# A change to a kernel

A Trainium2 kernel in raw Bass. Each change is traced through the code before it is run; then its result is given, and at the end why.

## The inputs

From the reference program:

~~~python
D_MODEL = 1024
BATCH = 1
SEQ = 2048
DEPTH = 1
CHUNK = 64
N_META = 16
Q_BLOCK = 128
MIX_WIDTH = D_MODEL
EPS = 1e-6
NEG = -1e30
DA_HEADS = 4
DA_WIDTH = MIX_WIDTH // 2
DA_V_DIM = DA_WIDTH // DA_HEADS
DA_HEAD_DIM = DA_V_DIM // 2
DA_QK = DA_HEADS * 2 * DA_HEAD_DIM
MLA_HEADS = 4
MLA_WIDTH = MIX_WIDTH - DA_WIDTH
MLA_V = MLA_WIDTH // MLA_HEADS
MLA_NOPE = 128
MLA_ROPE = 64
MLA_Q_RANK = D_MODEL // 4
MLA_KV_RANK = D_MODEL // 8
ROPE_THETA = 10000.0
IN_SIZES = (DA_QK, DA_QK, DA_WIDTH, MLA_Q_RANK, MLA_KV_RANK, MLA_ROPE)
IN_WIDTH = sum(IN_SIZES)
IN_SPLITS = tuple(int(s) for s in np.cumsum(IN_SIZES)[:-1])
D_FF = 4 * D_MODEL
kernel_name = "hymba_diffattn_mla_sandwich_block"
_drawn_inputs = setup_inputs
def setup_inputs(seed: int = 0) -> dict:
    key = jax.random.key(seed)
    ks = jax.random.split(key, 24)
    f32 = jnp.float32
    def nrm(k, shape, scale):
        return jax.random.normal(k, shape, f32) * scale
    def gain(k, shape):
        return 1.0 + 0.02 * jax.random.normal(k, shape, f32)
    return {
        "x": nrm(ks[0], (BATCH, SEQ, D_MODEL), 1.0),
        "meta_tokens": nrm(ks[1], (N_META, D_MODEL), 1.0),
        "g_attn_pre": gain(ks[2], (DEPTH, D_MODEL)),
        "w_in": nrm(ks[3], (DEPTH, D_MODEL, IN_WIDTH), D_MODEL ** -0.5),
        "da_lambda_q1": nrm(ks[4], (DEPTH, DA_HEAD_DIM), 0.1),
        "da_lambda_k1": nrm(ks[5], (DEPTH, DA_HEAD_DIM), 0.1),
        "da_lambda_q2": nrm(ks[6], (DEPTH, DA_HEAD_DIM), 0.1),
        "da_lambda_k2": nrm(ks[7], (DEPTH, DA_HEAD_DIM), 0.1),
        "g_da_sub": gain(ks[8], (DEPTH, DA_V_DIM)),
        "g_mla_q": gain(ks[9], (DEPTH, MLA_Q_RANK)),
        "w_mla_q_up": nrm(ks[10], (DEPTH, MLA_Q_RANK, MLA_HEADS * (MLA_NOPE + MLA_ROPE)), MLA_Q_RANK ** -0.5),
        "g_mla_kv": gain(ks[11], (DEPTH, MLA_KV_RANK)),
        "w_mla_kv_up": nrm(ks[12], (DEPTH, MLA_KV_RANK, MLA_HEADS * (MLA_NOPE + MLA_V)), MLA_KV_RANK ** -0.5),
        "w_o": nrm(ks[13], (DEPTH, MIX_WIDTH, D_MODEL), MIX_WIDTH ** -0.5),
        "g_attn_post": gain(ks[14], (DEPTH, D_MODEL)),
        "g_mlp_pre": gain(ks[15], (DEPTH, D_MODEL)),
        "w_ff1": nrm(ks[16], (DEPTH, D_MODEL, D_FF), D_MODEL ** -0.5),
        "w_ff2": nrm(ks[17], (DEPTH, D_FF, D_MODEL), D_FF ** -0.5),
        "g_mlp_post": gain(ks[18], (DEPTH, D_MODEL)),
    }
def setup_inputs(seed=0):
    import zlib
    import numpy as np
    out = dict(_drawn_inputs(seed))
    spreads = {}
    factors = {'g_da_sub': 26.389,
     'g_mla_q': 8.0,
     'g_mla_kv': 8.0,
     'g_attn_post': 10.396,
     'g_mlp_pre': 38.593,
     'g_mlp_post': 62.882,
     'da_lambda_k1': 4.626,
     'da_lambda_q2': 4.882}
    for name, (base, spread) in spreads.items():
        noise = np.random.default_rng([zlib.crc32(name.encode()), seed]).standard_normal(out[name].shape)
        drawn = base * np.exp(spread * noise) if base else spread * noise
        out[name] = __import__('jax').numpy.asarray(drawn.astype(out[name].dtype))
    for name, factor in factors.items():
        out[name] = (out[name] * factor).astype(out[name].dtype)
    return out
~~~

## The kernel

This version passes the check below. Parts that the changes do not touch are left out, as marked.

~~~python
import math
from contextlib import ExitStack
import numpy as np
import concourse.bass as bass
from concourse import mybir
F32 = mybir.dt.float32
F32R = mybir.dt.float32r
ALU = mybir.AluOpType
ACT = mybir.ActivationFunctionType
AX = mybir.AxisListType
P = 128
D = 1024
SEQ = 2048
META = 16
L = SEQ + META
CHUNK = 64
NT = SEQ // P
KD = D // P
# ... lines 19 to 21 left out
DA_H, DA_HD, DA_V = 4, 64, 128
# ... lines 23 to 50 left out
class Memory:
    def __init__(self, nc, ctx, used):
        self.nc, self.ctx, self.used, self.sems = nc, ctx, used, []
        ctx.callback(self.close)
# ... lines 55 to 58 left out
    def ps(self, name, cols=512):
        return self.ctx.enter_context(self.nc.psum_tensor(name, [P, cols], F32))
# ... lines 61 to 69 left out
class Projection:
    def __init__(self, mem):
        self.w_hi, self.w_lo = (mem.sb(f"w_{s}", [P, 2, KD * P], F32R) for s in ("hi", "lo"))
        self.o_hi, self.o_lo = (mem.sb(f"o_{s}", [P, L], F32R) for s in ("hi", "lo"))
        self.stored = [mem.sem(f"qk_stored{q}") for q in range(len(EVEN_CHUNKS))]
        self.w_hi_ready, self.w_lo_ready = mem.sem("cv_w_hi_ready"), mem.sem("cv_w_lo_ready")
# ... lines 76 to 78 left out
def in_proj(nc, io, scr, u_hi, u_lo, ident, g_col, eps, cv_w, up, shared):
    NM, NQ, FIRST, STEP = 2 * DA_W // P, len(EVEN_CHUNKS), 2, 2
# ... lines 81 to 83 left out
    w_hi, w_lo, o_hi, o_lo, stored = shared.w_hi, shared.w_lo, shared.o_hi, shared.o_lo, shared.stored
    with ExitStack() as ctx:
        mem = Memory(nc, ctx, io.used)
# ... lines 87 to 95 left out
        ps = [mem.ps(f"qk_ps{q}") for q in range(NQ - 1)] + [pt[0][:, 0:512]]
        const_loaded, eps_ready = mem.sem("ni_const_loaded"), mem.sem("ni_eps_ready")
# ... lines 98 to 102 left out
        w_gained, w_hi_ready, w_lo_ready = (mem.sem(f"qk_w_{s}") for s in ("gained", "hi_ready", "lo_ready"))
# ... lines 104 to 114 left out
        with nc.Block() as block:
# ... lines 116 to 292 left out
            def _(pe):
# ... lines 294 to 308 left out
                def product(m, u):
                    pe.wait_ge(w_lo_ready, m + 1)
                    for q, (c0, n) in enumerate(EVEN_CHUNKS):
                        if isinstance(m, int) and m == FIRST:
                            pe.wait_ge(lo_ready, NQ * FIRST - (1 if q == 0 else 0))
                        else:
                            pe.wait_ge(lo_ready, NQ * (m - 1) + q + 1)
                        sums(ps[q], u, c0, n)
# ... lines 317 to 339 left out
def cv_proj(nc, io, scr, u_hi, u_lo, ident, g_col, eps, cv_w, up, shared):
    W = CV_W
    NP = 4
    with ExitStack() as ctx:
        mem = Memory(nc, ctx, io.used)
        w_hi = [shared.w_hi, mem.sb("cv_w_hi", [P, 2, KD * P], F32R)]
        w_lo = [shared.w_lo, mem.sb("cv_w_lo", [P, 2, KD * P], F32R)]
# ... lines 347 to 355 left out
        ps = [mem.ps(f"cv_ps{i}") for i in range(2)]
        pt = [mem.ps(f"cv_pt{i}") for i in range(2)]
        w_loaded, w_gained = mem.sem("cv_w_loaded"), mem.sem("cv_w_gained")
        w_hi_ready, w_lo_ready = shared.w_hi_ready, shared.w_lo_ready
# ... lines 360 to 368 left out
        with nc.Block() as block:
# ... lines 370 to 507 left out
            def _(pe):
                def product(m):
                    c0, rows = TILES[m % N]
                    if m >= N + 2:
                        pe.wait_ge(v_copied, m - 1 - N)
                    elif m >= 2:
                        pe.wait_ge(cn_ready, m - 1)
                    for k in range(KD):
                        if m % N == 0 and k % KP == 0:
                            pe.wait_ge(w_lo_ready, NP * (m // N) + k // KP + 1)
                        for i, (a, w) in enumerate(((u_hi, w_hi), (u_hi, w_lo), (u_lo, w_hi))):
                            t = pe.matmul(ps[m % 2][0:rows, :], a[:, k, c0:c0 + rows], quarter_of(w, k // KP)[:, k % KP],
                                          start=(k == 0 and i == 0), stop=(k == KD - 1 and i == 2))
                        if m == N - 1 and k % KP == KP - 1 and k < KD - 1:
                            t.then_inc(w_read, 1)
                    t.then_inc(sums_ready, 1)
# ... lines 524 to 541 left out
WQ = NQF + 2 * NR
# ... lines 543 to 558 left out
        to = up.q_raw[:, k]
# ... lines 560 to 572 left out
def mla_up(nc, io, scr, ident, up, ahead):
    KQ = QR // P
    NPC = SEQ // 512
    with ExitStack() as ctx:
        mem = Memory(nc, ctx, io.used)
# ... lines 578 to 587 left out
        w_hi = mem.sb("mu_w_hi", [P, KQ, WQ], F32R)
        w_lo = mem.sb("mu_w_lo", [P, KQ, WQ], F32R)
        trig = mem.sb("mu_trig", [P, 2, SEQ])
        rot = mem.sb("mu_rot", [P, 2, 2, 512])
        NB = 8
        ps = [mem.ps(f"mu_ps{i}") for i in range(NB)]
# ... lines 594 to 612 left out
        bank, first_banks = 0, []
# ... lines 614 to 625 left out
        def cols(piece):
# ... lines 627 to 639 left out
        with nc.Block() as block:
# ... lines 641 to 678 left out
            def _(act):
                act.wait_ge(up.gained, KQ)
                act.activation(w_hi[:, :, NQF:WQ], q_raw[:, :, NQF:WQ], ACT.Copy).then_inc(rope_w_hi, 1)
                for i, (kind, *_) in enumerate(jobs):
                    if i in WO_AT:
                        part = WO_AT[i]
                        act.wait_ge(wo_loaded, 16 * part + 16)
                        if part:
                            act.preload_act_table_set("natural_log_exp_and_others")
                            act.wait_ge(sums_ready, jobs.index(("vo", 1, 1)) + 1)
# ... lines 689 to 697 left out
            def _(dve):
                dve.wait_ge(rope_w_hi, 1)
                dve.tensor_tensor(w_lo[:, :, NQF:WQ], q_raw[:, :, NQF:WQ], f32(w_hi[:, :, NQF:WQ]), ALU.subtract).then_inc(rope_w_lo, 1)
                for i, (kind, *args) in enumerate(jobs):
# ... lines 702 to 704 left out
                    if kind in ("turn", "fold"):
                        hi, lo = folded(i)
                        dve.wait_ge(fold_hi_ready, folds.index(i) + 1)
                        dve.tensor_tensor(lo, at(i)[:, :], f32(hi), ALU.subtract).then_inc(taken["dve"], 1)
                    elif kind == "rope":
# ... lines 710 to 714 left out
                        for part in range(2):
                            dve.tensor_tensor(rot[:, r % 2, part], ps[(first_banks[i] + part) % NB][:, :],
                                              trig[:, part, cols(args[0])], ALU.mult).then_inc(rot_ready, 1)
# ... lines 718 to 722 left out
            def _(pe):
# ... lines 724 to 728 left out
                def made(job):
                    pe.wait_ge(taken["dve"], taken_by[jobs.index(job)])
                for i, (kind, *args) in enumerate(jobs):
# ... lines 732 to 748 left out
                    elif kind == "vo":
                        h, half = args
# ... lines 751 to 795 left out
def load_q(sp, scr, ahead, h, g):
    for j, src in enumerate((scr.qk_hi, scr.qk_lo)):
        sp.dma_start(f32(ahead.q[64 * j:64 * j + 64, g % 2]),
                     by_component(src, h, slice(META + 512 * g, META + 512 * g + 512))).then_inc(ahead.q_loaded[g % 2], 16)
def load_first_head(sp, io, scr, ahead, g):
    c0, n = KEY_PIECES[g]
    cols, back_cols = slice(c0, c0 + n), slice(L - c0 - n, L - c0)
    if g < 2:
        load_q(sp, scr, ahead, 0, g)
    for j, src in enumerate((scr.qk_hi, scr.qk_lo)):
        for half in range(2):
            sp.dma_start(f32(ahead.keys[half * 64:half * 64 + 64, j::2, cols]),
                         by_component(src, DA_H, cols)).then_inc(ahead.start_loaded[g], 16)
    sp.dma_start(ahead.bias[:, back_cols], io.bias[0, :, back_cols]).then_inc(ahead.start_loaded[g], 16)
def load_latent_q(sp, scr, ahead, h, pair, u, g):
    cols, q_raw = slice(512 * g, 512 * g + 512), f32(ahead.q[:, g % 2])
    sp.dma_start(q_raw[:, 0], flat(scr.mq[ds(h, 1), :, cols])).then_inc(ahead.latent_q_loaded[g % 2], 16)
    for half in range(2):
        sp.dma_start(q_raw[64 * half:64 * half + 64, 1],
                     flat(scr.mqr[ds(pair, 1), u * 64:u * 64 + 64, cols])).then_inc(ahead.latent_q_loaded[g % 2], 16)
class LatentStart:
    def __init__(self, nc, mem, ctx, da_ctx):
        right = lambda ctx, name, shape, dt=F32: aligned(nc, ctx, name, shape, dt, side="right")
        self.o_out = right(ctx, "o_out", [P, 2, 512])
        with ExitStack() as place:
            self.second = right(place, "da_second", [P, 2, L])
        self.qs = right(ctx, "ml_qs", [P, 2, 3, 512], F32R)
        right(da_ctx, "da_second_rest", [P, 2 * L + -2 * L % P - 6 * 512])
        self.q_hi_ready, self.q_split = mem.sem("ml_q_hi_ready"), mem.sem("ml_q_split")
def attention(nc, io, scr, ident, ahead, latent):
    H = DA_H
# ... lines 827 to 829 left out
    with ExitStack() as ctx:
        mem = Memory(nc, ctx, io.used)
# ... lines 832 to 848 left out
        NSB = 4
        ps_s = [mem.ps(f"da_ps_s{i}") for i in range(NSB)]
# ... lines 851 to 940 left out
            return [("product" if t < tiles_of(g) else "out", b, g) + ((t,) if t < tiles_of(g) else ())
                    for b, g in groups for t in range(tiles_of(g) + 1)]
# ... lines 943 to 958 left out
        def first_tile(g, t):
            return max(0, t - 1 - 4 * g)
# ... lines 961 to 967 left out
        with nc.Block() as block:
            @block.sync
            def _(sp):
                def load_keys(h, u):
                    for j, src in enumerate((scr.qk_hi, scr.qk_lo)):
                        for half in range(2):
                            sp.dma_start(f32(keys[u][half * 64:half * 64 + 64, j::2, :]),
                                         by_component(src, h + DA_H, slice(0, L))).then_inc(keys_loaded[u], 16)
# ... lines 976 to 981 left out
                def load_v(h, g):
                    cols = ds(h * P, P)
                    sp.dma_start(v[:, 4 * g:4 * g + 4, :],
                                 scr.v[META + 512 * g:META + 512 * g + 512, cols].rearrange("(t p) n -> p t n", p=P)).then_inc(v_loaded[g], 16)
                    if g == 0:
                        sp.dma_start(v_meta[:, :], scr.v[0:META, cols]).then_inc(v_loaded[g], 16)
# ... lines 988 to 992 left out
                def head(h, pair, u):
                    first, last = isinstance(h, int) and h == 0, isinstance(h, int) and h == H - 1
# ... lines 995 to 1139 left out
            def _(pe):
# ... lines 1141 to 1156 left out
                def turn(h, g, t, u, **at):
# ... lines 1158 to 1162 left out
                    elif not (isinstance(h, int) and h == 0):
                        pe.wait_ge(copied, NKT * (h - 1) + last_user(n, NTB) + 1)
                    for b in range(first_tile(g, t), 4):
                        m = pe.transpose(ps_t[n % NTB][0:rows_of, P * b:P * b + P], row(4 * g + b, u)[:, k0:k0 + rows_of], ident[:, :])
                    m.then_inc(pT_ready, 1)
                def product(h, g, t, **at):
                    n, rows_of = kt_base[g] + t, key_cols(t)[1]
                    pe.wait_ge(copied, NKT * h + n + 1)
                    if t == 0:
                        pe.wait_ge(v_loaded[0], 32 * (h + 1))
                        if not (isinstance(h, int) and h == 0 and g == 0):
                            pe.wait_ge(o_copied, NG * h + g)
                    elif t % 4 == 1 and t > 1:
                        pe.wait_ge(v_loaded[t // 4], 16 * (h + 1))
                    c0 = P * first_tile(g, t)
                    pe.matmul(ps_o[:, c0:512], v_meta[:, :] if t == 0 else v[:, t - 1], pT[0:rows_of, n % NPT, c0:512],
# ... lines 1179 to 1185 stand in the diff
        self.qs, self.o_out = latent.qs, latent.o_out
        self.q_hi_ready, self.q_split = latent.q_hi_ready, latent.q_split
        self.y = self.v_raw[:, 0:2 * KD].rearrange("p (u k) t -> p u k t", u=2)
        first = self.qs[:, :, :, :].rearrange("p a b n -> p (a b n)")
        self.y_hi, self.y_lo, self.y_hi_second = (first[:, D * i:D * i + D].rearrange("p (k t) -> p k t", k=KD) for i in range(3))
        self.w_hi, self.w_lo = ([wide[:, k, D * i:D * i + D] for k in range(self.W_AHEAD)] for i in range(2))
        self.y_loaded = [mem.sem(f"mo_y_loaded{u}") for u in range(2)]
        self.w_loaded = [mem.sem(f"mo_w_loaded{v}") for v in range(4)]
        self.w_gained, self.w_hi_ready, self.w_lo_ready = (mem.sem(f"mo_{s}") for s in ("w_gained", "w_hi_ready", "w_lo_ready"))
        self.sq_ready, self.mean_ready, self.log_ready, self.rstd_ready, self.normed = (
# ... lines 1196 to 1201 stand in the diff
def load_mix_y(sp, scr, mix, t, u):
    sp.dma_start(mix.y[:, u], scr.yT[:, :, ds(t * P, P)].rearrange("f p t -> p f t")).then_inc(mix.y_loaded[u], 16)
def latent_attention(nc, io, scr, ident, work, ahead, mix):
    H = MLA_H
    NG = NT // 4
    scale = MLA_SCALE
    with ExitStack() as ctx:
        mem = Memory(nc, ctx, io.used)
# ... lines 1210 to 1228 left out
        NSB = 4
        ps_s = [mem.ps(f"ml_ps_s{i}") for i in range(NSB)]
# ... lines 1231 to 1309 left out
            return [("product" if t < tiles_of(g) else "out", b, g) + ((t,) if t < tiles_of(g) else ())
                    for b, g in groups for t in range(tiles_of(g) + 1)]
# ... lines 1312 to 1331 left out
        def first_tile(g, t):
            return max(0, t - 1 - 4 * g)
        def last_user(n, slots):
            return max(a for a in range(NKT) if a % slots == n)
        with nc.Block() as block:
            @block.sync
            def _(sp):
# ... lines 1339 to 1366 left out
                sp.dma_start(work[:, :, :], io.w_o[0, 0:DA_W, :].rearrange("(k p) n -> p k n", p=P)).then_inc(w_o_loaded, 16)
# ... lines 1368 to 1375 left out
                sp.wait_ge(o_stored[0], 16 * (2 * (H - 1) + 1))
                sp.wait_ge(v_split, NG + 1)
# ... lines 1378 to 1386 stand in the diff
                    hold(pool, inv_ready, NT * h + i + 1)
                    pool.tensor_scalar(row(i, u), row(i, u), inv[:, i % 2:i % 2 + 1], 1.0, ALU.mult, ALU.mult).then_inc(probs_ready, 1)
# ... lines 1389 to 1395 left out
                for k in range(DA_H):
                    pool.tensor_scalar(work[:, k], work[:, k], g_sub[:, 1:2], 1.0, ALU.mult, ALU.mult).then_inc(mix.w_gained, 1)
            @block.scalar
            def _(act):
# ... lines 1400 to 1403 left out
                def high(h, g, t, **at):
                    n, c0, rows_of = kt_base[g] + t, P * first_tile(g, t), key_cols(t)[1]
# ... lines 1406 to 1435 left out
                def split_w(k):
                    act.wait_ge(mix.w_gained, k + 1)
                    act.activation(mix.w_hi[k], work[:, k], ACT.Copy).then_inc(mix.w_hi_ready, 1)
                def last_high(h, g, t, **at):
# ... lines 1440 to 1445 left out
                    if t == 6:
                        act.wait_ge(mix.mean_ready, 1)
                        act.activation(y_rstd, ps_s[0][:, :], ACT.Ln, bias=eps[:, :]).then_inc(mix.log_ready, 1)
                        act.wait_ge(mix.log_ready, 1)
                        act.activation(y_rstd, y_rstd, ACT.Exp, scale=-0.5).then_inc(mix.rstd_ready, 1)
# ... lines 1451 to 1461 stand in the diff
                    i, k0, w = chunks[n]
                    g = i // 4
# ... lines 1464 to 1473 left out
                    dve.tensor_tensor_reduce(out=row(i, u)[:, k0:k0 + w], in0=ps_s[n % NSB][:, 0:w],
# ... lines 1475 to 1498 left out
                def split_q(h, g, **at):
# ... lines 1500 to 1503 left out
                    lower = slice(ROPE, 2 * ROPE)
# ... lines 1505 to 1508 left out
                def split_w(k):
                    dve.wait_ge(mix.w_hi_ready, k + 1)
                    dve.tensor_tensor(mix.w_lo[k], work[:, k], f32(mix.w_hi[k]), ALU.subtract).then_inc(mix.w_lo_ready, 1)
                def last_low(h, g, t, **at):
# ... lines 1513 to 1516 left out
                                          ALU.mult).then_inc(mix.normed, 1)
# ... lines 1518 to 1528 stand in the diff
                    i, k0, w = chunks[n]
# ... lines 1530 to 1536 left out
                    cols = slice(P * b, P * b + P)
                    q_hi, q_lo, q_rope = (qs[:, g % 2, j, cols] for j in range(3))
# ... lines 1539 to 1541 left out
                    for j, (q, k) in enumerate(pairs):
                        m = pe.matmul(ps_s[n % NSB][:, 0:w], q, k, start=j == 0, stop=j == len(pairs) - 1)
# ... lines 1544 to 1555 left out
                def product(h, g, t, **at):
                    n, rows_of = kt_base[g] + t, key_cols(t)[1]
                    pe.wait_ge(lo_copied, NKT * h + n + 1)
                    if t == 0:
                        if not (first_head(h) and g == 0):
                            pe.wait_ge(o_copied, NG * h + g)
                    if first_head(h) and (t == 0 or t % 4 == 1):
                        pe.wait_ge(v_split, 2 + max(0, t - 1) // 4)
                    c0 = P * first_tile(g, t)
                    at_v = NT if t == 0 else t - 1
                    terms = [(v, p[0:rows_of, n % NPT, c0:512]) for v, p in ((v_hi, pT_hi), (v_lo, pT_hi), (v_hi, pT_lo))]
                    for j, (v, p) in enumerate(terms):
                        m = pe.matmul(ps_o[:, c0:512], v[0:rows_of, at_v], p, start=t == 0 and j == 0,
                                      stop=t == tiles_of(g) - 1 and j == 2)
                    m.then_inc(pv_done, 1)
                def last_turn(h, g, t, u, **at):
                    turn(h, g, t, u, **at)
                    if t == 4:
                        pe.wait_ge(mix.sq_ready, 1)
# ... lines 1575 to 1580 stand in the diff
KINDS = ("p1", "p5", "p6", "p3", "p7", "p2", "p4")
SUMS = {"p5": 0, "p6": 1, "p7": 2, "p4": 3}
# ... lines 1583 to 1587 left out
def quarter(io, scr, g, rows, cols):
    if g < FF1_GROUPS:
        c0 = 1024 * g + 512 * cols
        return scr.u[:, KH * rows:KH * rows + KH, c0:c0 + 512]
    r0 = 1024 * (g - FF1_GROUPS) + 512 * rows
    return io.w_ff2[0, r0:r0 + 512, 512 * cols:512 * cols + 512].rearrange("(k p) n -> p k n", p=P)
# ... lines 1594 to 1597 left out
class Ring:
    JOBS = {2: 1, 6: 2, 10: 3, 19: 4, 23: 5}
    def __init__(self, nc, mem):
        self.tile = [mem.sb(f"ring{i}", [P, KH, 512]) for i in range(3)]
        self.loaded = [mem.sem(f"ring_loaded{i}") for i in range(3)]
        self.t_made, self.t_stored = mem.sem("ring_t_made"), mem.sem("ring_t_stored")
        order = [("sum", 0), ("moving", 0)]
        order += [("sum", g) for n, g in self.JOBS.items() if n < GROUPS[0]] + [("moving", 1)]
        order += [("sum", g) for n, g in self.JOBS.items() if n > GROUPS[0]]
        order += [("moving", g) for g in range(FF1_GROUPS, len(GROUPS))]
        self.count, loads = {}, [0, 0, 0]
        for what, g in order:
            names = ([("sum", g, i) for i in range(4)] if what == "sum" else
                     [("moving", g, kind) for kind in (KINDS if g else ("p3", "p2", "p4"))])
            for name in names:
                slot = self.slot(*name)
                loads[slot] += 1
                self.count[name] = loads[slot]
        self.sum_order = [g for what, g in order if what == "sum"]
    def slot(self, what, g, name):
        return (0, 1, 2, 0)[name] if what == "sum" else (len(KINDS) * g + KINDS.index(name)) % 3
    def of(self, g, kind):
        return self.tile[self.slot("moving", g, kind)][:, :, :]
    def load(self, sp, source, *name):
        slot = self.slot(*name)
        sp.dma_start(self.tile[slot][:, :, :], source).then_inc(self.loaded[slot], 16)
    def wait_loaded(self, engine, *name):
        engine.wait_ge(self.loaded[self.slot(*name)], 16 * self.count[name])
    def sums_before(self, g):
        return 4 * self.sum_order.index(g)
def load_first_quarters(sp, io, scr, ring, g):
    for i, place in enumerate(((0, 0), (0, 1), (1, 1))):
# ... lines 1630 to 1656 left out
def stationary_tiles(nc, mem):
    raw = Arrays()
    raw.tile = mem.sb("st_raw", [P, 2, 2, KD, P])
    raw.loaded = [mem.sem(f"st_raw_loaded{u}") for u in range(2)]
    return raw
def load_stationary(sp, io, scr, raw, n):
    u, g = n % 2, group_of(n)
    at = n - first_of(g)
    for r in range(2):
# ... lines 1666 to 1668 left out
        else:
            m0 = KD * (g - FF1_GROUPS)
            src = scr.hid[2 * at + r, :, m0:m0 + KD, :]
        sp.dma_start(raw.tile[:, u, r], src).then_inc(raw.loaded[u], 16)
class First:
    def __init__(self, nc, mem):
        self.mv_hi, self.mv_lo, self.st_hi, self.st_lo = {}, {}, {}, {}
        for k in KINDS[:2]:
            self.mv_hi[k], self.mv_lo[k] = (mem.sb(f"ff_mv_{s}_{k}", [P, KH, 512], F32R) for s in ("hi", "lo"))
            self.st_hi[k], self.st_lo[k] = (mem.sb(f"ff_st_{s}_{k}", [P, KH, P], F32R) for s in ("hi", "lo"))
        self.mv_hi_ready, self.mv_lo_ready, self.st_hi_ready, self.st_lo_ready, self.sum_made, self.product_done = (
            mem.sem(f"ff_{s}") for s in ("mv_hi_ready", "mv_lo_ready", "st_hi_ready", "st_lo_ready", "sum_made", "product_done"))
        self.pieces = mem.sb("ff_pieces", [P, 8 * 512])
        self.h_stored, self.u_stored = ([mem.sem(f"ff_{s}_stored{u}") for u in range(2)] for s in ("h", "u"))
        self.ps_x = mem.ps("ff_ps_x0")
        self.ps_r = mem.ps("ff_ps_r")
        self.ps_m = [mem.ps(f"ff_ps_m{i}", D) for i in range(2)]
    def more_stationary(self, nc, ctx):
        for k in KINDS[2:4]:
            self.st_hi[k], self.st_lo[k] = (aligned(nc, ctx, f"ff_st_{s}_{k}", [P, KH, P], F32R) for s in ("hi", "lo"))
    def more_moving(self, wide):
        for i, k in enumerate(KINDS[2:4]):
            self.mv_hi[k], self.mv_lo[k] = (wide[:, 2 * i + j, 0:4 * 512].rearrange("p (k n) -> p k n", k=KH) for j in range(2))
    def sums(self):
        return {"p5": self.ps_r[:, :], "p6": self.ps_m[0][:, 512:D], "p7": self.ps_m[1][:, 0:512], "p3": self.ps_m[1][:, 512:D]}
    def wait_stored(self, engine, *which):
        for sems in which:
            for sem in sems:
                engine.wait_ge(sem, 16 * NT // 2)
def mix_out(nc, io, scr, work, ident, ring, raw, early, mix):
    with ExitStack() as ctx:
        mem = Memory(nc, ctx, io.used)
        xres, hn = work[:, 0:2], work[:, 2:4]
        w_hi, w_lo = (had + [rest[:, k] for k in range(KD - len(had))] for had, rest in
                      ((had, mem.sb(f"mo_w_{s}", [P, KD - len(had), D], F32R)) for s, had in (("hi", mix.w_hi), ("lo", mix.w_lo))))
# ... lines 1704 to 1706 left out
        y_hi, y_lo = [mix.y_hi, mix.y_hi_second], [mix.y_lo, mem.sb("mo_y_lo", [P, KD, P], F32R)[:, :, :]]
# ... lines 1708 to 1713 left out
        ps_r, ps_m = early.ps_r, early.ps_m
        ps_t = mem.ps("mo_ps_t", D)
        const_loaded, const_set = mem.sem("mo_const_loaded"), mem.sem("mo_const_set")
        w_loaded, w_hi_ready, w_lo_ready, y_loaded = mix.w_loaded, mix.w_hi_ready, mix.w_lo_ready, mix.y_loaded
        x_loaded = [mem.sem(f"mo_x_loaded{u}") for u in range(2)]
        sq_ready, mean_ready, y_log_ready, y_rstd_ready, y_normed = mix.sq_ready, mix.mean_ready, mix.log_ready, mix.rstd_ready, mix.normed
        y_hi_ready, y_lo_ready, mix_ready = mix.y_hi_ready, mix.y_lo_ready, mem.sem("mo_mix_ready")
# ... lines 1721 to 1737 left out
        with nc.Block() as block:
            @block.sync
            def _(sp):
                def load_x(t, u):
                    sp.dma_start(xres[:, u], flat(io.x[:, ds(t * P, P), :])).then_inc(x_loaded[u], 16)
                def store_u(t, u):
# ... lines 1744 to 1751 stand in the diff
                for t in range(2):
                    sp.wait_ge(w_lo_ready, t + 5)
                    load_x(t, t)
                for n in range(2):
                    load_stationary(sp, io, scr, raw, n)
                def body(s, u, nth, prep, post, first):
                    if not post:
                        return
                    if prep:
                        hold(sp, y_lo_ready, s - 1)
                        load_mix_y(sp, scr, mix, s, u)
                    if isinstance(s, int) and s == FIRST_SUM + 4:
                        store_sum(sp, scr, ring, 0, "p5")
                    if isinstance(s, int) and s == FIRST_SUM + 5:
# ... lines 1766 to 1774 left out
                    cols = ds((s - 2) * P, P)
                    hold(sp, h_ready, s - 1)
                    sp.dma_start(io.out[0, cols, :], h[:, u]).then_inc(h_stored[u], 16)
# ... lines 1778 to 1804 left out
            def _(act):
                act.wait_ge(const_set, 2)
                def split_w(k):
                    if k >= 4:
                        act.wait_ge(w_loaded[k % 4], 16)
                    act.activation(w_hi[k], work[:, k % 4], ACT.Copy).then_inc(w_hi_ready, 1)
# ... lines 1811 to 1814 left out
                def rstd(src, s, u, at):
# ... lines 1816 to 1818 left out
                    act.activation(stat[:, u, at + 1:at + 2], stat[:, u, at:at + 1], ACT.Ln, bias=eps[:, :], scale=1.0 / D).then_inc(stat_step, 1)
                    act.wait_ge(stat_step, n + 2)
                    act.activation(stat[:, u, at + 2:at + 3], stat[:, u, at + 1:at + 2], ACT.Exp, scale=-0.5).then_inc(stat_step, 1)
                def body(s, u, nth, prep, post, first):
                    if post:
                        act.wait_ge(mix_ready, s - 1)
# ... lines 1825 to 1835 left out
                    if prep:
# ... lines 1837 to 1841 left out
                        act.activation(y_hi[u], y[:, u], ACT.Copy).then_inc(y_hi_ready, 1)
# ... lines 1843 to 1845 left out
                    if isinstance(s, int) and s == FIRST_SUM + 2:
                        ring.wait_loaded(act, "sum", 0, 0)
                        split_moving("p1", ring.tile[0][:, :, :])
                        act.wait_ge(raw.loaded[0], 32)
# ... lines 1850 to 1863 left out
            def _(dve):
                def split_w(k):
                    dve.wait_ge(w_hi_ready, k + 1)
                    dve.tensor_tensor(w_lo[k], work[:, k % 4], f32(w_hi[k]), ALU.subtract).then_inc(w_lo_ready, 1)
                def split_moving(kind, src):
                    dve.wait_ge(early.mv_hi_ready, KINDS.index(kind) + 1)
                    dve.tensor_tensor(early.mv_lo[kind][:, :, :], src, f32(early.mv_hi[kind][:, :, :]),
                                      ALU.subtract).then_inc(early.mv_lo_ready, 1)
                def split_stationary(kind, src):
                    dve.wait_ge(early.st_hi_ready, KINDS.index(kind) + 1)
                    dve.tensor_tensor(early.st_lo[kind][:, :, :], src, f32(early.st_hi[kind][:, :, :]),
                                      ALU.subtract).then_inc(early.st_lo_ready, 1)
                def body(s, u, nth, prep, post, first):
                    if post:
# ... lines 1878 to 1883 stand in the diff
                        dve.wait_ge(x_loaded[u], 16 * nth)
                        dve.wait_ge(post_ready, s - 1)
                        dve.tensor_tensor(h[:, u], h[:, u], xres[:, u], ALU.add).then_inc(h_ready, 1)
                    if prep:
# ... lines 1888 to 1891 left out
                        dve.tensor_tensor(y_lo[u], y[:, u], f32(y_hi[u]), ALU.subtract).then_inc(y_lo_ready, 1)
                    if isinstance(s, int) and s == FIRST_SUM + 2:
                        split_moving("p1", ring.tile[0][:, :, :])
                        split_stationary("p1", raw.tile[:, 0, 0, 0:KH])
                    for i in range(4):
                        if isinstance(s, int) and s == SUM_AT[i]:
                            make_sum(dve, ring, 0, i)
                    if isinstance(s, int) and s == FIRST_SUM + 3:
                        split_moving("p5", ring.tile[0][:, :, :])
                    a11, a12, a21, a22 = (raw.tile[:, 0, r, KH * i:KH * i + KH] for r in range(2) for i in range(2))
                    if isinstance(s, int) and s == NT:
                        dve.wait_ge(raw.loaded[0], 32)
# ... lines 1904 to 1907 left out
                    if isinstance(s, int) and s == NT + 1:
# ... lines 1909 to 1912 left out
                    if post:
                        dve.wait_ge(hT_ready, s - 1)
                        if not (isinstance(s, int) and s == 2):
                            dve.wait_ge(u_stored[1 - u], 16 * (nth - 1 + u))
                        dve.tensor_tensor(u_out, ps_t[:, :].rearrange("p (k t) -> p k t", k=KD),
                                          g_pre[:, :].unsqueeze(2).broadcast_to([P, KD, P]), ALU.mult).then_inc(u_ready, 1)
# ... lines 1919 to 1938 stand in the diff
                    for k in range(KH):
                        for i, (w, a) in enumerate(((early.st_hi, early.mv_hi), (early.st_hi, early.mv_lo), (early.st_lo, early.mv_hi))):
                            m = pe.matmul(bank, w[kind][:, k], a[kind][:, k], start=k == 0 and i == 0, stop=k == KH - 1 and i == 2,
                                          skip_group_check=True)
                    m.then_inc(early.product_done, 1)
                def body(s, u, nth, prep, post, first):
                    has_product = not isinstance(s, int) or 1 <= s <= NT
                    if has_product:
# ... lines 1947 to 1958 stand in the diff
                        first_product("p5", ps_m[0][:, 0:512])
                    if post:
                        pe.wait_ge(hn_ready, s - 1)
                        if not (isinstance(s, int) and s == 2):
# ... lines 1963 to 1967 left out
def mlp(nc, io, scr, ring, raw, early, wide):
# ... lines 1969 to 1971 left out
    with ExitStack() as ctx:
        mem = Memory(nc, ctx, io.used)
# ... lines 1974 to 2026 left out
        def nth(n, first=0):
# ... lines 2028 to 2038 left out
        def piece_place(out, name, n):
            row, half = int(name[1]) - 1, int(name[2]) - 1
# ... lines 2041 to 2044 left out
        def stationary(kind, u):
            if kind in ps_sum:
                return ps_sum[kind][:, :].rearrange("p (k c) -> p k c", k=KH)
            row, half = {"p1": (0, 0), "p2": (0, 1), "p4": (1, 1)}[kind]
            return raw.tile[:, u, row, KH * half:KH * half + KH]
        with nc.Block() as block:
            @block.sync
            def _(sp):
# ... lines 2053 to 2088 left out
                def middle(n):
# ... lines 2090 to 2104 left out
                    if n == SUMMED + 1:
                        sp.wait_ge(mv_lo_ready, all_made)
                        sp.dma_start(g_post, io.g_mlp_post.broadcast_to([P, D]).rearrange("p (h n) -> p h n", h=2)).then_inc(gain_loaded, 16)
# ... lines 2108 to 2167 left out
            def _(act):
                def split(kind, n):
                    if kind in ps_sum:
                        act.wait_ge(sum_made, sum_count("p3", n))
                    else:
                        act.wait_ge(raw.loaded[n % 2], 2 * nth(n))
# ... lines 2174 to 2184 left out
                def take(kind, n, tile, bank, taken, free=None):
# ... lines 2186 to 2188 left out
                    act.activation(tile, bank[:, :], ACT.Copy).then_inc(taken, 1)
# ... lines 2190 to 2194 left out
                def squares(n, names):
                    u = n % 2
                    act.wait_ge(mv_lo_ready, all_made)
                    for name in names:
                        row, half = int(name[1]) - 1, int(name[2]) - 1
# ... lines 2200 to 2208 left out
                        act.activation(junk[:, PIECES.index(name), :], piece[name][u], ACT.Square,
                                       accum_out=sq[:, u, half, row:row + 1]).then_inc(sq_ready, 1)
                def rstd(n, r0, r1):
# ... lines 2212 to 2215 left out
                    act.activation(stat[:, u, 1, r0:r1], stat[:, u, 0, r0:r1], ACT.Ln, bias=eps[:, :], scale=1.0 / D).then_inc(log_ready, 1)
# ... lines 2217 to 2264 left out
            def _(dve):
                def made_sums(n):
                    u = n % 2
                    dve.wait_ge(raw.loaded[u], 2 * nth(n))
# ... lines 2269 to 2305 left out
                def scale(n, names, r0, r1):
# ... lines 2307 to 2309 left out
                    for name in names:
                        row, half = int(name[1]) - 1, int(name[2]) - 1
# ... lines 2312 to 2378 left out
            def _(pe):
                def product(kind, n, bank, start, stop):
                    pe.wait_ge(st_lo_ready, split_count(kind, n))
                    if n == first_of(group_of(n)):
                        pe.wait_ge(mv_lo_ready, moving_count(kind, group_of(n)))
                    for k in range(KH):
                        for i, (w, a) in enumerate(((st_hi, mv_hi), (st_hi, mv_lo), (st_lo, mv_hi))):
                            m = pe.matmul(bank[:, :], w[kind][:, k], a[kind][:, k], start=start and k == 0 and i == 0,
                                          stop=stop and k == KH - 1 and i == 2, skip_group_check=True)
                    m.then_inc(product_done, 1)
# ... lines 2389 to 2422 left out
def build(nc, ins, out):
    io, scr = Arrays(), Arrays()
# ... lines 2425 to 2429 left out
     scr.acc) = (nc.dram_tensor(f"scr_{n}", s, F32).ap() for n, s in SCRATCH.items())
    with ExitStack() as ctx:
        mem = Memory(nc, ctx, io.used)
        ident = mem.sb("ident", [P, P])
        ctx.enter_context(nc.sbuf_tensor("right_edge", [P, 88], F32, side="right"))
# ... lines 2435 to 2449 left out
        with ExitStack() as mix_ctx:
            mix_mem = Memory(nc, mix_ctx, io.used)
            with ExitStack() as da_ctx:
                latent = LatentStart(nc, mix_mem, mix_ctx, da_ctx)
                attention(nc, io, scr, ident, ahead, latent)
            clear_used(nc, io.used)
            work = aligned(nc, mix_ctx, "work", [P, DA_H, D], side="right")
            mix = MixStart(nc, mix_mem, mix_ctx, wide, latent)
            latent_attention(nc, io, scr, ident, work, ahead, mix)
            ahead_ctx.close()
            ring, raw, early = Ring(nc, mem), stationary_tiles(nc, mem), First(nc, mem)
            early.more_moving(wide)
            with ExitStack() as place:
                early.more_stationary(nc, place)
            mix_out(nc, io, scr, work, ident, ring, raw, early, mix)
        mlp(nc, io, scr, ring, raw, early, wide)
# ... lines 2466 to 2500 left out
~~~

## The check

Each version is built for the chip and then run in the instruction-level simulator with its race detector on. The run must end, and the outputs must be finite and agree with the reference within bounds. A version can fail by a data race, a semaphore race, a deadlock, NaN or inf, wrong values, a read of memory that it has not written, or a refusal by the build. The simulator fills memory that was never written with NaN and refuses most reads of bytes that still belong to an earlier tile.

## Change 1, to the kernel above

~~~diff
--- before.py
+++ after.py
@@ -1179,7 +1179,7 @@
                               start=t == 0, stop=t == tiles_of(g) - 1).then_inc(pv_done, 1)
                 heads(pe, {"chunk": scores, "turn": turn, "product": product})
 class MixStart:
-    W_AHEAD, W_IN_WALK = 4, 2
+    W_AHEAD = 4
     def __init__(self, nc, mem, ctx, wide, latent):
         right = lambda name, shape, dt=F32: aligned(nc, ctx, name, shape, dt, side="right")
         self.v_raw = right("ml_v_raw", [P, NT + 1, P])
@@ -1196,6 +1196,10 @@
             mem.sem(f"mo_y_{s}") for s in ("sq", "mean", "log", "rstd", "normed"))
         self.y_hi_ready, self.y_lo_ready = mem.sem("mo_y_hi_ready"), mem.sem("mo_y_lo_ready")
         self.o_stored = [mem.sem(f"ml_o_stored{u}") for u in range(2)]
+    def three_terms(self, pe, bank, y, w, k, cols):
+        for i, (a, b) in enumerate(((0, 0), (0, 1), (1, 0))):
+            m = pe.matmul(bank, y[a][:, k], w[b][:, cols], start=k == 0 and i == 0, stop=k == KD - 1 and i == 2, skip_group_check=True)
+        return m
 def load_mix_w(sp, scr, work, mix, k):
     sp.wait_ge(mix.w_lo_ready, k - 3)
     sp.dma_start(work[:, k % 4], scr.w_vo[k - DA_H]).then_inc(mix.w_loaded[k % 4], 16)
@@ -1378,9 +1382,10 @@
                 for t in range(2):
                     load_mix_y(sp, scr, mix, t, t)
                 store(H - 1, 2)
-                for k in range(4, 4 + mix.W_IN_WALK):
+                for k in range(4, KD - 1):
                     load_mix_w(sp, scr, work, mix, k)
                 store(H - 1, 3)
+                load_mix_w(sp, scr, work, mix, KD - 1)
             @block.gpsimd
             def _(pool):
                 def scaled(h, i, u, **at):
@@ -1451,11 +1456,10 @@
                     if t == 9:
                         act.wait_ge(mix.normed, 1)
                         act.activation(mix.y_hi, mix.y[:, 0], ACT.Copy).then_inc(mix.y_hi_ready, 1)
-                    if t in (11, 14):
-                        split_w((11, 14).index(t))
+                    for k in range(mix.W_AHEAD):
+                        if t == (11, 14, 16, 16)[k]:
+                            split_w(k)
                 heads(act, {"exp": exp, "turn": high, "out": out, "split_q": split_q, "split_next_q": split_next_q, "split_v": split_v}, {"turn": last_high})
-                for k in range(mix.W_IN_WALK, mix.W_AHEAD):
-                    split_w(k)
             @block.vector
             def _(dve):
                 def chunk(h, n, pair, u):
@@ -1518,11 +1522,10 @@
                     if t == 10:
                         dve.wait_ge(mix.y_hi_ready, 1)
                         dve.tensor_tensor(mix.y_lo, mix.y[:, 0], f32(mix.y_hi), ALU.subtract).then_inc(mix.y_lo_ready, 1)
-                    if t in (12, 15):
-                        split_w((12, 15).index(t))
+                    for k in range(mix.W_AHEAD):
+                        if t == (12, 15, 16, 16)[k]:
+                            split_w(k)
                 heads(dve, {"chunk": chunk, "scale": invert, "turn": low, "split_q": split_q, "split_next_q": split_next_q, "split_v": split_v}, {"turn": last_low})
-                for k in range(mix.W_IN_WALK, mix.W_AHEAD):
-                    split_w(k)
             @block.tensor
             def _(pe):
                 def scores(h, n, pair, u):
@@ -1575,6 +1578,10 @@
                         pe.wait_ge(scores_read, NCH * H)
                         pe.matmul(ps_s[0][:, :], ones, sq, start=True, stop=True).then_inc(mix.mean_ready, 1)
                 heads(pe, {"chunk": scores, "turn": turn, "product": product}, {"turn": last_turn})
+                pe.wait_ge(mix.y_lo_ready, 1)
+                for k in range(mix.W_AHEAD):
+                    pe.wait_ge(mix.w_lo_ready, k + 1)
+                    mix.three_terms(pe, ps_s[2][:, :], (mix.y_hi, mix.y_lo), (mix.w_hi[k], mix.w_lo[k]), k, slice(0, 512))
 GROUPS = (16, 16, 8, 8, 8, 8)
 FF1_GROUPS = 2
 KH = KD // 2
@@ -1744,8 +1751,6 @@
                     hold(sp, u_ready, t + 1)
                     sp.dma_start(scr.u[:, :, ds(t * P, P)], u_out).then_inc(u_stored[u], 16)
                 sp.dma_start(g_pre[:, :], io.g_mlp_pre).then_inc(const_loaded, 16)
-                for k in range(4 + mix.W_IN_WALK, KD):
-                    load_mix_w(sp, scr, work, mix, k)
                 for sem in mix.o_stored:
                     sp.wait_ge(sem, 16 * 2 * MLA_H)
                 sp.dma_start(g_post, io.g_attn_post.broadcast_to([P, D])).then_inc(const_loaded, 16)
@@ -1878,6 +1883,8 @@
                         if not first:
                             dve.wait_ge(h_stored[u], 16 * (nth - 1))
                             dve.wait_ge(hn_ready, s - 3)
+                        else:
+                            dve.wait_ge(const_loaded, 32)
                         dve.wait_ge(stat_step, 6 * (s - 2) + 3)
                         dve.scalar_tensor_tensor(out=h[:, u], in0=ps_m[u][:, :], scalar=stat[:, u, 2:3], in1=g_post[:, :],
                                                  op0=ALU.mult, op1=ALU.mult).then_inc(post_ready, 1)
@@ -1919,20 +1926,20 @@
                     if isinstance(s, int) and s == 0:
                         for k in range(mix.W_AHEAD, KD):
                             split_w(k)
-                dve.wait_ge(const_loaded, 32)
                 steps(dve, body)
             @block.tensor
             def _(pe):
                 pe.wait_ge(const_set, 2)
-                def product(s, u, half):
+                def product(u, half, blocks=range(KD)):
                     cols = slice(512 * half, 512 * half + 512)
-                    for k in range(KD):
-                        if isinstance(s, int) and s == 1 and half == 0:
-                            pe.wait_ge(w_lo_ready, k + 1)
-                        for i, (a, w) in enumerate(((y_hi, w_hi), (y_hi, w_lo), (y_lo, w_hi))):
-                            m = pe.matmul(ps_m[1 - u][:, cols], a[1 - u][:, k], w[k][:, cols],
-                                          start=k == 0 and i == 0, stop=k == KD - 1 and i == 2)
+                    for k in blocks:
+                        m = mix.three_terms(pe, ps_m[1 - u][:, cols], (y_hi[1 - u], y_lo[1 - u]), (w_hi[k], w_lo[k]), k, cols)
                     return m
+                def first_tile():
+                    product(1, 1, range(mix.W_AHEAD))
+                    for k in range(mix.W_AHEAD, KD):
+                        pe.wait_ge(w_lo_ready, k + 1)
+                        product(1, 0, (k,))
                 def first_product(kind, bank):
                     pe.wait_ge(early.mv_lo_ready, KINDS.index(kind) + 1)
                     pe.wait_ge(early.st_lo_ready, KINDS.index(kind) + 1)
@@ -1947,12 +1954,16 @@
                         pe.wait_ge(y_lo_ready, s)
                         if not isinstance(s, int) or s >= 3:
                             pe.wait_ge(post_ready, s - 2)
-                        product(s, u, 0)
+                        if isinstance(s, int) and s == 1:
+                            first_tile()
+                        else:
+                            product(u, 0)
                     if prep:
                         pe.wait_ge(sq_ready, s + 1)
                         pe.matmul(ps_r[:, :], ones[:, :], sq[:, :], start=True, stop=True).then_inc(mean_ready, 1)
                     if has_product:
-                        product(s, u, 1).then_inc(mix_ready, 1)
+                        first = isinstance(s, int) and s == 1
+                        product(u, 1, range(mix.W_AHEAD, KD) if first else range(KD)).then_inc(mix_ready, 1)
                     if isinstance(s, int) and s == NT + 1:
                         first_product("p1", early.ps_x[:, :])
                         pe.wait_ge(post_ready, NT - 1)
~~~

### Trace

1. The hunks in order.
 - `MixStart`: `W_IN_WALK` goes, `W_AHEAD = 4` stays.
 - `three_terms`: three matmuls for one k block, `start` at k 0, `stop` at k 7, group check skipped.
 - Latent SP: blocks 4, 5, 6 load into `work[:, 0..2]` before `store(H - 1, 3)`, and block 7 after it.
 - Latent Activation and Vector: `split_w(2)` and `split_w(3)` move from after `heads` to t 16.
 - Latent PE: after `heads`, blocks 0..3 of tile 0, columns 0:512, go to `ps_s[2]`.
 - `mix_out` SP: loads of blocks 6 and 7 go.
 - `mix_out` Vector: `const_loaded` 32 is awaited at the first post step.
 - `mix_out` PE: `product` takes blocks, and `first_tile` does the remainder for s 1.

2. Which bank is `ps_s[2]`? Latent attention makes `ps_s = [mem.ps(f"ml_ps_s{i}") for i in range(NSB)]` with 512 fp32 columns each, 2 KiB, one bank. If nothing precedes them, they are banks 0..3. After that context closes, `First` makes `ps_x`, `ps_r`, then `ps_m[0]` with 1024 columns: banks 0, 1, 2-3. `ps_m[0][:, 0:512]` is then bank 2, the same as `ps_s[2]`. Lines 1210 to 1228 are left out and could hold an earlier bank. The printed count of `First` (1+1+2+2) plus `ps_t` (2) makes 8 and leaves no shift on that side.

3. Does the partial sum survive? At s = 1, u = 1, the target is `ps_m[1 - u]` = `ps_m[0]`. `first_tile` calls `product(1, 1, range(4))`: columns 512:1024, bank 3, `start` at k 0. The Trainium skill's PSUM page says that this clears written bits over that 2 KiB bank only, so bank 2 keeps its bits. Then `product(1, 0, (k,))` for k = 4..7 writes bank 2 without `start` and accumulates. After the two blocks PE runs the mean for s = 1 into `ps_r`, bank 1. No printed matmul starts a group in bank 2 between the two blocks. The later `product(u, 1, range(4, 8))` adds to bank 3, with only bank 2's `product(1, 0, (k,))` and the `ps_r` matmul between.

4. Are the terms complete? Half 0: 0..3 in latent attention and 4..7 in `first_tile`. Half 1: 0..3, then 4..7. Each k appears once per half with the terms hi·hi, hi·lo, lo·hi, as before. For s ≥ 2, `product(u, 0)` and `product(u, 1)` use all eight. `.then_inc(mix_ready, 1)` is on the last matmul of half 1, and PE completes matmuls in order, so it also covers bank 2.

5. Does the new PE write to bank 2 meet a reader? Scores in `ps_s` are read by Vector. `last_turn` at t 4 has `pe.wait_ge(scores_read, NCH * H)`, the count for every chunk of every head, so the reads are over. Activation's later Ln reads `ps_s[0]`, a different bank. No printed line uses bank 2 after that. Closed.

6. Are the new PE operands written? `pe.wait_ge(mix.y_lo_ready, 1)` follows Vector's subtract, which itself waited for `y_hi_ready`. `pe.wait_ge(mix.w_lo_ready, k + 1)` follows `dve.wait_ge(mix.w_hi_ready, k + 1)`. Both weights and both y parts are ready for k 0..3. They are F32R SBUF tiles: `y_hi` is [P, 8, P], so `[:, k]` is [128, 128]; `w_hi[k][:, 0:512]` is [128, 512]. Both are legal. In `mix_out` PE uses blocks 0..3 with no new wait, but the same engine already waited for counts 1..4. Blocks 4..7 wait for 5..8.

7. Does `y_hi[0]` stay intact from latent attention into s = 1? It lives in `latent.qs`, held by `mix_ctx`. Its next writer is the split of tile 2 at s = 2. The matmul that ends the new reading range is still the one which raises `mix_ready`, so the moment of last use is unchanged.

8. Do the earlier splits overwrite live data? Tiles of the last group are t 0..16, so t 16 exists only there and each split runs once: k 0 at 11, k 1 at 14, k 2 and 3 at 16 on Activation; 12, 15, 16, 16 on Vector. They write `wide[:, 2]` and `wide[:, 3]`, before the last products rather than after `out`. Does anything still read those? `latent_attention` does not receive `wide`, and its printed PE product operands are named `v_hi`, `v_lo`, `pT_hi`, `pT_lo`. The allocation lines 2435 to 2449 are left out. If `wide` were key storage, step 5's wait frees it. If it were the probability rows still turned, columns of `wide[:, 0]` would already be overwritten at t 11 in the passing kernel, while `first_tile(3, 13) = 0` still needs row 12. Nothing printed makes slots 2 and 3 live.

9. Can the splits at t 16 deadlock? Activation waits for `w_gained` 3 and 4. Pool raises these after its last scaling, which precedes the last group's turns and does not need t 16. Vector waits for `w_hi_ready` 3 and 4 from Activation, whose splits do not wait for Vector's. PE's product 16 needs `lo_copied`; the printed t branches add work only beside the turn, and no split waits for PE. No cycle.

10. SP: `load_mix_w` waits for `w_lo_ready` k - 3, that is 1, 2, 3, before `store(H - 1, 3)`. The third comes from Vector at t 16, which does not need that store. Block 7 waits for 4. Each overwrites `work[:, k % 4]` after Vector's read; Activation's and Pool's uses precede it through `w_hi_ready` and `w_gained`. `w_loaded[0..3]` get 16 once each, and `split_w` waits for 16. The order with `load_x` stands: `w_lo_ready` 5 and 6. `scr.w_vo[2..3]` come from `mla_up`, two phases earlier; their store wait is left out.

11. The moved `const_loaded` wait. The two printed loads, `g_pre` and `g_post`, give 32. For post at s 2, `else` must be taken, since the other arm would wait for `hn_ready` at -1, and x's `16 * nth` shows nth 1. `g_post` is first read just after, and `g_pre` later in the same post. The writes at s 0 and 1 no longer wait for `o_stored` by way of SP. They are printed as `y_lo[u]` and the `w_lo` splits. `o_out` is held by `mix_ctx`, so new tiles such as `mo_w_lo` cannot land on it while its last store drains. `h` is written after the wait.

12. Names: `three_terms` uses the global `KD`. The assignment to `first` in PE's body replaces a parameter that no printed PE line uses later. The printed uses of `W_IN_WALK` are all removed.

13. No fault was found. The riskiest access is the accumulation carried across two phases in bank 2. `pe.wait_ge(scores_read, NCH * H)` closes the race there, and the bank-wide reach of `start` keeps bank 3's group away from it. What remains is the hidden placement of `wide` and of the banks. The forecast is a pass.

Verdict before the run: it passes the check (chance of passing: 83 in 100).

### Result

The version read memory that it had not written, or went out of bounds.

~~~text
RuntimeError: Attempt to read data for psum tensor ff_ps_m0 (id: 37) accessed memory that's potentially conflicting with
  - ml_ps_s2 (line 60, 
~~~

## Trying a fix

Steps 2 and 3 placed `ps_s[2]` and `ps_m[0][:, 0:512]` in one bank and carried the sum across on written bits. The refused read is of `ff_ps_m0` (id 37), against `ml_ps_s2`, allocated at line 60; the message is cut there. Blocks 0..3 were written as `ml_ps_s2`, whose context closes with `latent_attention`. `First` then makes a new tensor, and `product(1, 0, (k,))` from k 4 has `start` false, so it must read the old bytes: likely the read refused. The new matmuls into `ps_s[2]` set it off. A repair can give the sum one tensor in both phases, living through `mlp`. `mix_mem` closes too early, and an added tensor beside the four score banks may not fit. So the outer `mem` makes `ff_ps_m0`, and its halves serve as score buffers 2 and 3.

~~~diff
--- before.py
+++ after.py
@@ -1232,5 +1232,5 @@
         g_sub = mem.sb("ml_g_sub", [P, 2])
         NSB = 4
-        ps_s = [mem.ps(f"ml_ps_s{i}") for i in range(NSB)]
+        ps_s = [mem.ps(f"ml_ps_s{i}") for i in range(NSB - 2)] + [mix.ps_m0[:, 512 * i:512 * i + 512] for i in range(2)]
         ps_t = [mem.ps(f"ml_ps_t{i}") for i in range(NTB)]
         ps_o = mem.ps("ml_ps_o")
@@ -1690,5 +1690,5 @@
         self.ps_x = mem.ps("ff_ps_x0")
         self.ps_r = mem.ps("ff_ps_r")
-        self.ps_m = [mem.ps(f"ff_ps_m{i}", D) for i in range(2)]
+        self.ps_m = [mem.ps_m0, mem.ps("ff_ps_m1", D)]
     def more_stationary(self, nc, ctx):
         for k in KINDS[2:4]:
@@ -2467,4 +2467,6 @@
             work = aligned(nc, mix_ctx, "work", [P, DA_H, D], side="right")
             mix = MixStart(nc, mix_mem, mix_ctx, wide, latent)
+            mem.ps_m0 = mem.ps("ff_ps_m0", D)
+            mix.ps_m0 = mem.ps_m0
             latent_attention(nc, io, scr, ident, work, ahead, mix)
             ahead_ctx.close()
~~~

Both halves of the sum now name `ff_ps_m0`, so the accumulating matmul reads its own tensor. PSUM totals hold: two banks outside plus two inside replace four for scores, and `First` still ends with six. Scores keep four separate banks, and the half in columns 512:1024 starts in its own bank. Risks are a left-out use of `ps_s` that needs a tensor instead of a slice, and a later fault that the refusal hid, in the early splits or the moved waits. Chance of passing: 82 in 100.

The patched version passed the check.

The run confirms that one `ff_ps_m0` serving both phases is accepted and that the outputs agree; it was not run on a chip. It does not show which instruction read. The patch only quiets the check: the same matmuls still accumulate over written bits in one bank, although the physical banks probably shift. No wait is added, and nothing of change 1 is given up. The hunks were not tested singly.

## Why change 1 failed

The deciding rule comes from the check's own text: most reads of bytes that still belong to an earlier tile are refused. The rule makes no exception for a right address or value. Before the change each sum began and ended under one tensor. By the Trainium skill's PSUM page, written bits belong to physical PSUM and tensors aliasing a bank share them, so the chip would accumulate as intended and only the checker objects. This holds if `ps_s[2]` and `ps_m[0][:, 0:512]` are the same bank, as step 2 placed them; the message shows that the two tensors overlap, but lines 1210 to 1228 are left out.

The trace in hindsight. Step 3 went wrong, and step 13 with it. Step 3 asked only "Does the partial sum survive?" and settled it by written bits. That was sound for the chip, but assumed that the simulator follows physical bytes and not the tensor that owns them.

Step 6 asked who had written the SBUF operands; no step asked it of the accumulator that a `start`-false matmul reads. The printed code gives both names, and the check states that it refuses most reads of bytes of an earlier tile. Step 4's split of half 0, four blocks under one name and four under the other, was already the failing order. Step 13 called this access the riskiest and tested it for a race and for cleared bits only. Its "No fault was found" and its list of what remains were therefore wrong: the ownership fault lay in printed lines.

The count of eight banks in step 2 is right, and the patched version keeps it. The run of the patched version showed no second fault.

To carry over. When a change carries a PSUM partial sum across two allocation scopes, check that every write of the sum, every accumulating matmul and the final read use the same tensor, as well as the same bank and intact written bits. A matching address with intact written bits is enough for the chip but not for this simulator.
